# A change to a kernel

A Trainium2 kernel in raw Bass. Each change is traced through the code before it is run; then its result is given, and at the end why.

## The inputs

From the reference program:

~~~python
D_MODEL = 1024
BATCH = 1
SEQ = 1024
DEPTH = 2
SSM_HEADS = 16
SSM_HEAD_DIM = 64
SSM_INNER = SSM_HEADS * SSM_HEAD_DIM
SSM_GROUPS = 2
SSM_STATE = 128
SSM_CONV = 5
SSM_CHUNK = 128
SSM_XBC = SSM_INNER + 2 * SSM_GROUPS * SSM_STATE
POOL_WIDTH = D_MODEL
POOL_WINDOWS = (2, 4, 8, 16)
POOL_GROUP = POOL_WIDTH // len(POOL_WINDOWS)
EVEN_IN = SSM_INNER + SSM_XBC + 2 * SSM_HEADS + POOL_WIDTH
EVEN_MIX = SSM_INNER + POOL_WIDTH
ATT_HEADS = 8
ATT_HEAD_DIM = 64
ATT_BLOCK = 128
REL_BUCKETS = 32
REL_MAX_DIST = 128
FF = 2816
FF_CONV = 3
EPS = 1e-6
N_EVEN = (DEPTH + 1) // 2
N_ODD = DEPTH // 2
kernel_name = 'hybrid_ssd_pool_diffattn_encoder'
~~~

The reference program's inputs, by name, type and shape:

~~~text
x: float32 [1, 1024, 1024]
c: float32 [1, 1024]
norm_g: float32 [2, 4, 1024]
w_ada: float32 [2, 1024, 6144]
b_ada: float32 [2, 6144]
e_w_in: float32 [1, 1024, 3616]
e_conv_w: float32 [1, 5, 1536]
e_conv_b: float32 [1, 1536]
e_dt_bias: float32 [1, 2, 16]
e_a_log: float32 [1, 2, 16]
e_d_skip: float32 [1, 16]
e_ssm_norm: float32 [1, 1024]
e_pool_w: float32 [1, 4, 256, 256]
e_pool_scale: float32 [1, 1024]
e_w_out: float32 [1, 2048, 1024]
o_w_qkv: float32 [1, 1024, 3072]
o_lam_q1: float32 [1, 64]
o_lam_k1: float32 [1, 64]
o_lam_q2: float32 [1, 64]
o_lam_k2: float32 [1, 64]
o_subln: float32 [1, 128]
o_w_o: float32 [1, 1024, 1024]
rel_table: float32 [32, 8]
f_w_up: float32 [2, 1024, 5632]
f_conv_w: float32 [2, 3, 2816]
f_conv_b: float32 [2, 2816]
f_w_down: float32 [2, 2816, 1024]
~~~

## The kernel

This version passes the check below. Parts that the changes do not touch are left out, as marked.

~~~python
from contextlib import ExitStack
import numpy as np
import concourse.bass as bass
from concourse import mybir
P = 128
SEQ = 1024
D = 1024
KT = D // P
CH = SEQ // P
HALF = 512
SSM_HEADS, SSM_HEAD_DIM, SSM_GROUPS, SSM_STATE = 16, 64, 2, 128
HPG = SSM_HEADS // SSM_GROUPS
SSM_XBC = 1024 + 2 * SSM_GROUPS * SSM_STATE
POOL_WINDOWS = (2, 4, 8, 16)
ATT_HEADS, ATT_DH = 8, 64
FF = 2816
EPS = 1e-6
LAM_INIT = 0.8 - 0.6 * float(np.exp(-0.3))
MASKED = -float(2 ** 100)
STRIP = 2048 - P
F32 = mybir.dt.float32
F32R = mybir.dt.float32r
ALU = mybir.AluOpType
ACT = mybir.ActivationFunctionType
ds = bass.ds
P_BADA, P_C, P_SSMN, P_PSC, P_SUBLN = 0, 96, 104, 112, 120
P_NG, P_CW = 0, 64
P_FCW, P_FCB, P_CB = 0, 66, 110
U_DT, U_U, U_XS, U_Z = 0, 1, 9, 21
U_OUTB, U_OUTA = 29, 37
# ... lines 31 to 37 stand in the diff
    with ctx:
        base = (nc.sbuf_base + 31) // 32 * 32
        KB = 1024
        def at(name, kb, shape, dt=F32):
            return nc.alloc_sbuf_tensor_at(name, shape, dt, offset=base + int(kb * KB))
        def sem(name):
            return ctx.enter_context(nc.semaphore(name))
        X = at("x_res", 0, [P, KT, SEQ])
        Hh = at("h_hi", 32, [P, KT, SEQ], F32R)
        Hl = at("h_lo", 64, [P, KT, SEQ], F32R)
        Hf = at("h_unnormed", 32, [P, KT, SEQ])
        w_raw = at("w_raw", 96, [P, 2, 1024])
        w_hi = at("w_hi", 104, [P, 2, 1024], F32R)
        w_lo = at("w_lo", 112, [P, 2, 1024], F32R)
        AR = 120
        w_f = at("w_first", AR, [P, 2, 1024])
        sq_sum = at("square_sum", AR + 36.25, [P, SEQ])
        sq = at("squares", AR + 40.5, [P, 2, SEQ])
        O = at("mix_out", AR + 49, [P, KT, SEQ])
        xin = at("x_in", AR, [P, CH, D])
        rows = at("param_rows", AR + 32, [P, 4, P])
# ... lines 59 to 64 stand in the diff
        CPW = 1028
        cp = at("conv_in", AR + 64, [P, 2, CPW])
        ca = at("conv_acc", AR + 72.25, [P, 2, SEQ])
        UPW = 1040
        up = at("pool_in", AR, [P, 2, UPW])
        ta = at("pool_a", AR + 8.25, [P, 2, UPW])
        tb = at("pool_b", AR + 16.5, [P, 2, UPW])
        pg = at("pool_g", AR + 25, [P, 2, SEQ])
        pool_w = at("pool_w", AR + 33, [P, 8, 256])
        edge = at("pool_edge", AR + 41, [P, 4, 16])
        dt_row = at("dt_rows", AR + 42, [P, SEQ])
        MS = AR + 82
        ident = at("ident", MS, [P, P])
        ones = at("ones", MS + 0.5, [P, P])
        par = at("params", MS + 1, [P, 4, P])
        mods = at("mods", MS + 3, [P, 96])
        coef = at("coef", MS + 3.375, [P, 8, 8])
        cs_c = at("silu_c", MS + 3.625, [P, 8])
        std = at("std", MS + 3.6875, [P, 8])
        rs = at("rstd", MS + 3.75, [P, 8])
        eps = at("eps", MS + 3.8125, [P, 8])
        lamv = at("lam_v", MS + 3.875, [P, 8])
        ada_r = [at("ada_part0", AR + 80.25, [P, 256]), at("ada_part1", MS + 4.25, [P, 256])]
        nlam = at("neg_lam", MS + 3.9375, [P, 8])
        NR = ADA_END - ADA_START
        pick = at("pick_row", MS + 5.25, [P, 2 * NR - 1])
        SHIFTS = ((0, 3), (1, 0), (1, 3))
        bhl = at("shift_split", MS + 5.5625, [P, len(SHIFTS), KT, 2], F32R)
        cv = at("shift_product", MS + 5.75, [P, 2, 2])
        c_in = at("shift_in_out", MS + 5.78125, [P, 2])
        pG = ctx.enter_context(nc.psum_tensor("psum_gemm", [P, 2, 1024], F32))
        pM = ctx.enter_context(nc.psum_tensor("psum_misc", [P, 2, 1024], F32))
        def scratch(name, shape):
            return nc.dram_tensor(name, shape, F32, kind="Internal").ap()
        z_dram = scratch("z_scratch", [KT, P, SEQ])
        yp_dram = scratch("yp_scratch", [KT, P, SEQ])
        acc_dram = scratch("acc_scratch", [KT, P, SEQ])
        o_dram = scratch("o_scratch", [ATT_HEADS, P, SEQ])
        dt_dram = scratch("dt_scratch", [32, SEQ])
        f_dram = scratch("bias_scratch", [ATT_HEADS, 2048])
        skew_dram = scratch("skew_scratch", [ATT_HEADS, P, STRIP])
        x_dram = scratch("x_scratch", [KT, P, SEQ])
        act_dram = scratch("ffn_act_scratch", [FF // P, P, SEQ])
        s_xsp = sem("x_moved")
        X_OUT, X_BACK = 32, 48
        s_loaded = [sem("w_loaded0"), sem("w_loaded1")]
        s_hi, s_lo, s_used = sem("w_hi_done"), sem("w_lo_done"), sem("w_used")
        s_par, s_xin = sem("params_then_resident_loaded2"), [sem("x_then_resident_loaded0"), sem("x_then_resident_loaded1")]
        s_atl, s_lam, s_f, s_fc, s_fs = (sem("att_tables_then_resident_loaded3"), sem("lambda_steps"), sem("bias_rows_done"),
                                                  sem("bias_rows_copied"), sem("bias_saved"))
        s_lexp = sem("lambda_exp")
        s_ident = sem("pool_constants_done")
        s_tap = sem("conv_first_tap")
        s_parT, s_parC = sem("params_transposed"), sem("params_copied")
        s_cs = sem("silu_c_done")
        s_xT, s_xC = sem("x_transposed"), sem("x_copied")
        s_adaF = [sem(f"ada_first_then_piece_loaded{n}") for n in range(4)]
# ... lines 122 to 127 stand in the diff
        s_t1, s_nh, s_nlV, s_nlP = sem("scaled"), sem("norm_hi_done"), sem("norm_lo_dve"), sem("norm_lo_pool")
        s_resV = sem("residual_added")
        s_hf, s_pair, s_wf = sem("unnormed_done"), sem("first_pair_step"), sem("w_first_loaded")
        s_raw = sem("unnormed_copied")
        s_small = sem("dve_steps_done")
        AT_FIRST, AT_KQ = (11, 23), 19
        s_pconst = sem("pool_const_then_ffn_act_saved")
        s_evin = [sem("inproj_evacuated0"), sem("inproj_evacuated1")]
        s_win, s_edge, s_pg = sem("window_then_t3_sum"), sem("edges_done"), sem("pool_g_done")
        s_ypm, s_ype = sem("yp_product"), sem("yp_evacuated")
        s_yps = [sem("yp_saved0"), sem("yp_saved1")]
        s_dts = sem("dt_saved")
        s_cch, s_conv, s_silu = sem("conv_step"), sem("conv_done"), sem("silu_done")
        s_zs = [sem("z_saved0"), sem("z_saved1")]
        s_init = sem("pads_zeroed")
        def unit_src(w, kt0, nk, c0, cw):
            return w.rearrange("(k p) n -> p k n", p=P)[:, ds(kt0, nk), ds(c0, cw)]
        def load_unit(sp, u0, i, src):
            s, nk = u0 % 2, src.shape[1]
            if u0 >= 2:
                sp.wait_ge(s_lo, u0 - 1 + 2 * i)
            sp.dma_start(w_raw[:, s, :].rearrange("p (k c) -> p k c", k=nk), src).then_inc(s_loaded[s], 16)
        def split_hi(act, u0, i=0):
            s = u0 % 2
            act.wait_ge(s_loaded[s], 16 * (u0 // 2 + 1) + 16 * i)
            if u0 >= 2:
                act.wait_ge(s_used, u0 - 1 + 2 * i)
            act.activation(w_hi[:, s], w_raw[:, s], ACT.Copy).then_inc(s_hi, 1)
        def split_lo(dve, u0, i=0):
            s = u0 % 2
            dve.wait_ge(s_hi, u0 + 1 + 2 * i)
            dve.tensor_tensor(w_lo[:, s], w_raw[:, s], w_hi[:, s].bitcast(F32), ALU.subtract).then_inc(s_lo, 1)
        def gemm_tile(pe, u0, ps, nk=KT, cw=P, m=0, rh=None, rl=None, k_wait=None, ks=None):
            s = u0 % 2
            for k in ks or range(nk):
                if k_wait:
                    k_wait(k)
                wh = w_hi[:, s, k * cw + m * P:k * cw + m * P + P]
                wl = w_lo[:, s, k * cw + m * P:k * cw + m * P + P]
                for n in range(2):
                    o, c = ps[:, n * HALF:(n + 1) * HALF], slice(n * HALF, (n + 1) * HALF)
                    pe.matmul(o, wh, rh[:, k, c], start=(k == 0), stop=False)
                    pe.matmul(o, wh, rl[:, k, c], start=False, stop=False)
                for n in range(2):
                    o, c = ps[:, n * HALF:(n + 1) * HALF], slice(n * HALF, (n + 1) * HALF)
                    last = pe.matmul(o, wl, rh[:, k, c], start=False, stop=(k == nk - 1))
            return last
        KIND = "xOOXOXOXO"
        add_p = [sum({"x": 0, "O": 0, "X": 0}[c] for c in KIND[:e]) for e in range(10)]
        add_v = [sum({"x": KT - 1, "O": KT - 1, "X": KT - 1}[c] for c in KIND[:e]) for e in range(10)]
        splits = [sum(KIND[f] in "xX" or f == 1 for f in range(e)) for e in range(10)]
        LO_POOL = 0
        def o_squares_act(act, e, ready):
# ... lines 181 to 197 left out
        def sums_pe(pe, tile, first=True, last=True):
            for c in range(CH):
                mm = pe.matmul(pM[:, 1, c:c + 1], tile[:, c * P:(c + 1) * P], ones[:, 0:1],
                               start=(first and c == 0), stop=last, skip_group_check=True)
# ... lines 202 to 210 left out
        def std_act(act, e):
            act.wait_ge(s_squ, e + 1)
            act.activation(std[:, 0:8], pM[:, 1, 0:8], ACT.Sqrt, bias=eps[:, 0:1], scale=1.0 / D).then_inc(s_std, 1)
# ... lines 214 to 223 left out
        def shift_pe(pe, e, u, x):
            s = (u + x) % 2
            pe.wait_ge(s_lo, u + x + 1)
            for w in (w_hi, w_lo):
                for k in range(KT):
                    mm = pe.matmul(pG[:, 0, 2 * x:2 * x + 2], w[:, s, k * P:(k + 1) * P],
                                   bhl[:, e // 2 - 1, k], start=(w is w_hi and k == 0), stop=(w is w_lo and k == KT - 1),
                                   skip_group_check=True)
            mm.then_inc(s_used, 1)
        def shift_act(act, u):
            act.wait_ge(s_used, u + 2)
            act.activation(cv[:].rearrange("p x b -> p (x b)"), pG[:, 0, 0:4], ACT.Copy)
# ... lines 236 to 266 left out
        def residual(who, eng, e, g, a=None, u=None):
# ... lines 268 to 284 left out
            elif who == "act":
                std_act(eng, e)
                if not last:
                    shift_act(eng, u)
                    for k in range(KT):
                        eng.wait_ge(s_resV, res_v(e, k))
                        eng.activation(Hf[:, k], X[:, k], ACT.Copy, scale=a(k)).then_inc(s_hf, 1)
# ... lines 292 to 306 left out
        def norm(who, eng, e, src, a, b, between=None, after_first=None):
# ... lines 308 to 319 left out
            if who == "pe":
# ... lines 321 to 323 left out
                if e == 0:
                    eng.wait_ge(s_fc, 4)
                    for _ in range(4):
                        eng.matmul(pG[:, 1, HALF:], X[:, 0, 0:P], X[:, 0, 0:HALF], start=True, stop=True)
            elif who == "act":
                std_act(eng, e)
                between(eng)
                for k in range(KT):
# ... lines 332 to 339 left out
                    else:
                        eng.activation(Hh[:, k], O[:, k], ACT.Copy).then_inc(s_nh, 1)
# ... lines 342 to 375 left out
        def ada_owner(b):
            if b < ADA_START:
                return s_adaV, ADA_DVE.index(b) + 1
            return s_adaV, len(ADA_DVE) + b - ADA_START + 1
        def ada_src(eng, b):
            if b >= ADA_END:
                ge(eng, s_late[b % 2], 16 * ((b - ADA_END) // 2 + 1))
                return ada_wl[:, b % 2]
            if b < ADA_START:
                eng.wait_ge(s_adaF[b // 2], 16)
                return ada_w0[:, b // 2, :, (b % 2) * 256:(b % 2) * 256 + 256]
            eng.wait_ge(s_adaL[b % 2], 16 * ((b - ADA_START) // 2 + 1))
            return ada_w[:, b % 2]
        def ada_part(b):
            if b < ADA_START:
                return ada_w0[:, b // 2, 0, (b % 2) * 256:(b % 2) * 256 + 256]
            return ada_wl[:, b % 2, 0] if b >= ADA_END else ada_r[b % 2][:]
        def ada_dve(dve, b):
            w = ada_src(dve, b)
            n = 7 * (ada_owner(b)[1] - 1)
            for k in range(KT):
                c = cs_c[:, k:k + 1]
                if k:
                    dve.wait_ge(s_avc, n + k)
                if k == KT - 1 and ADA_START + 2 <= b < ADA_END:
                    dve.wait_ge(s_red, b - 1)
                if k == 0:
                    dve.tensor_scalar(w[:, 0], w[:, 0], c, None, ALU.mult).then_inc(s_avc, 1)
                elif k < KT - 1:
                    dve.scalar_tensor_tensor(w[:, 0], w[:, k], c, w[:, 0], ALU.mult, ALU.add).then_inc(s_avc, 1)
                else:
                    dve.scalar_tensor_tensor(ada_part(b), w[:, k], c, w[:, 0], ALU.mult, ALU.add).then_inc(s_adaV, 1)
        def ada_pe(pe, b):
            pe.wait_ge(*ada_owner(b))
            if b >= ADA_END:
                r = b - ADA_END
                pe.matmul(pG[0:NR, 0, 512:768], pick[:, NR - 1 - r:2 * NR - 1 - r], ada_part(b), start=(r == 0),
                          stop=(b == ADA_ALL - 1), skip_group_check=True).then_inc(s_red, 1)
                return
            if b >= ADA_START:
                r = b - ADA_START
                pe.matmul(pM[0:NR, 1, 512:768], pick[:, NR - 1 - r:2 * NR - 1 - r], ada_r[b % 2][:], start=(r == 0),
                          stop=(r == NR - 1), skip_group_check=True).then_inc(s_red, 1)
                return
            for m in range(2):
                last = pe.matmul(pM[:, 1, 512 + 2 * b + m:513 + 2 * b + m], ada_part(b)[:, m * P:(m + 1) * P],
                                 ones[:, 0:1], start=True, stop=True)
            last.then_inc(s_red, 1)
        def ada_load(sp, b):
            if b >= ADA_START + 2:
                sp.wait_ge(*ada_owner(b - 2))
            l, c = divmod(b * 256, 6 * D)
            sp.dma_start(ada_w[:, b % 2], unit_src(io["w_ada"][l], 0, 8, c, 256)).then_inc(s_adaL[b % 2], 16)
        w_in = io["e_w_in"][0]
        w_out = io["e_w_out"][0]
        def pool_tile(j):
            return 2 * (3 - j // 2) + j % 2
        def in_cols(u):
            if u < U_U:
                return 1024 + SSM_XBC + 32 - P
            if u < U_XS:
                return 1024 + SSM_XBC + 32 + pool_tile(u - U_U) * P
            if u < U_Z:
                return 1024 + (u - U_XS) * P
            return (u - U_Z) * P
        def ada_of(u):
            if u < U_U:
                return []
            if u < U_XS:
                return [ADA_START + u - U_U - 2] if u >= U_U + 2 else []
            if u < U_Z:
                b = ADA_XS + sum(ADA_IN_XS[:u - U_XS])
                return list(range(b, b + ADA_IN_XS[u - U_XS]))
            if u - U_Z < 5:
                return [ADA_Z + 2 * (u - U_Z), ADA_Z + 2 * (u - U_Z) + 1]
            return [ADA_Z + 10 + u - U_Z - 5] if u < U_OUTB - 1 else []
        block = ctx.enter_context(nc.Block())
        def sp_program(sp):
            n_par = 0
            def prow(tile, r0, ap):
                nonlocal n_par
                sp.dma_start(rows[r0:r0 + ap.shape[0], tile, :], ap).then_inc(s_par, 16)
                n_par += 1
            prow(0, P_BADA, io["b_ada"].rearrange("l (r c) -> (l r) c", c=P))
            prow(0, P_C, io["c"].rearrange("a (r c) -> (a r) c", c=P))
            prow(0, P_SSMN, io["e_ssm_norm"].rearrange("a (r c) -> (a r) c", c=P))
            prow(0, P_PSC, io["e_pool_scale"].rearrange("a (r c) -> (a r) c", c=P))
            prow(0, P_SUBLN, io["o_subln"])
            prow(1, P_NG, io["norm_g"].rearrange("l j (r c) -> (l j r) c", c=P))
            prow(1, P_CW, io["e_conv_w"][0].rearrange("j (r c) -> (j r) c", c=P))
            prow(2, P_FCW, io["f_conv_w"][0].rearrange("j (r c) -> (j r) c", c=P))
            prow(2, P_FCB, io["f_conv_b"].rearrange("l (r c) -> (l r) c", c=P))
            prow(2, P_CB, io["e_conv_b"].rearrange("a (r c) -> (a r) c", c=P))
            prow(3, P_FCW, io["f_conv_w"][1].rearrange("j (r c) -> (j r) c", c=P))
            assert n_par == 11
            sp.dma_start(onehot[:], io["bucket_onehot"]).then_inc(s_atl, 16)
# ... lines 472 to 481 stand in the diff
                        load_unit(sp, u, 0, unit_src(w_in, 0, 8, in_cols(u), P))
                sp.dma_start(ada_w0[:, n], unit_src(io["w_ada"][0], 0, 8, n * 512, 512)).then_inc(s_adaF[n], 16)
            sp.wait_ge(s_xC, KT)
            sp.wait_ge(s_fs, 16)
            sp.dma_start(pool_w[:], io["e_pool_w"][0].rearrange("g (k p) d -> p (g k) d", p=P)).then_inc(s_pconst, 16)
            sp.dma_start(edge[:], io["pool_edge"].rearrange("(o g) e -> o g e", o=1).to_broadcast([P, 4, 16])
                         ).then_inc(s_pconst, 16)
            load_unit(sp, 2, 0, unit_src(w_in, 0, 8, in_cols(2), P))
            sp.wait_ge(s_nlV, KT)
            for u in range(0, U_OUTB):
                if u + 3 < U_OUTB:
                    load_unit(sp, u + 3, 0, unit_src(w_in, 0, 8, in_cols(u + 3), P))
                elif u + 3 < U_OUTB + 2:
                    load_unit(sp, u + 3, 0, unit_src(w_out, 8, 8, (u + 3 - U_OUTB) * P, P))
                for b in ada_of(u + 1) if u + 1 < U_OUTB else ():
                    ada_load(sp, b)
                if U_XS <= u + 1 < U_Z and not ADA_IN_XS[u + 1 - U_XS]:
                    q = (u + 1 - U_XS) // 6 * 4
                    sp.dma_start(x_dram[q:q + 4].rearrange("k p s -> p k s"), X[:, q:q + 4]).then_inc(s_xsp, 16)
            stream_rest(sp)
        def stream_rest(sp):
            def pairs(u0, n, src):
                with sp.Fori(0, n // 2) as i:
                    for s in range(2):
                        load_unit(sp, u0 + s, i, src(2 * i + s))
            pairs(U_OUTB + 2, 6, lambda j: unit_src(w_out, 8, 8, (j + 2) * P, P))
            pairs(U_OUTA, 8, lambda j: unit_src(w_out, 0, 8, j * P, P))
            ffn_stream(sp, 0, U_FFN0)
            wq = io["o_w_qkv"][0]
            ge(sp, s_wl, RING)
            for v in range(3 * ATT_HEADS):
                if v == 2:
                    ge(sp, s_pp, RING - 1)
                    load_first(sp, 4, U_ATT, [unit_src(wq, 0, 8, c * P, P) for c in (8, 0)])
                if v == 4:
                    sp.wait_ge(s_resV, res_v(4, KT - 1))
                    sp.dma_start(x_dram.rearrange("k p s -> p k s"), X[:]).then_inc(s_xsp, 16)
                h, j = v // 3, v % 3
                load_unit(sp, U_ATT + v, 0, unit_src(wq, 0, 8, (h + 8 * (1, 0, 2)[j]) * P, P))
            for j in range(8):
                if j == 4:
                    sp.wait_ge(s_xsp, X_BACK + 16)
                    sp.wait_ge(s_ol, 2 * KT)
                    sp.dma_start(X[:], x_dram.rearrange("k p s -> p k s")).then_inc(s_xsp, 16)
                load_unit(sp, U_WO + j, 0, unit_src(io["o_w_o"][0], 0, 8, j * P, P))
            ffn_stream(sp, 1, U_FFN1)
        def ffn_stream(sp, layer, u0):
            L = layer
            wu, wd = io["f_w_up"][L], io["f_w_down"][L]
            def up_src(x, t):
                return unit_src(wu, 0, 8, x * FF + t * P, P)
            def store(t):
# ... lines 534 to 585 left out
                if x == 128:
                    store(21)
                    for m in (10, 11) if L else ():
                        load_piece(m)
                if x == 113:
                    ge(sp, s_wl, RING * L + 7 * 16 + 6)
                    ge(sp, s_ps, 4 * (PAIRS * L + 17))
                    for r in range(4):
                        load_resident(r)
                if 120 <= x < 116 + len(PIECES) and not (L and x in (126, 127)):
                    load_piece(x - 116)
                if x == 119:
                    ge(sp, s_wl, RING * L + 7 * 17 + 6)
                    ge(sp, s_ps, 4 * (PAIRS * L + 18))
                    for m in range(4):
                        load_piece(m)
                for r in range(4, 44):
                    if r not in range(22, 26) and res_step(r - 4) == x:
                        load_resident(r)
                if x == 135:
                    ge(sp, s_xf, 48 * L + 16)
                    ge(sp, s_pp, RING * L + 7 * 17 + 3)
                    n = KT if L else 4
                    sp.dma_start(X[:, 0:n], x_dram[0:n].rearrange("k p s -> p k s")).then_inc(s_xf, 16)
                m = x - RING_UP
                for n, step in enumerate(LATE_AT):
                    if not L and m == step:
                        late_load(sp, ADA_END + n)
                if not L and m == LATE_END:
                    ge(sp, s_red, ADA_ALL + 1)
                    sp.dma_start(X[:, 4:KT], x_dram[4:KT].rearrange("k p s -> p k s")).then_inc(s_xf, 16)
                if x == 150:
                    for r in range(22, 26):
                        load_resident(r)
        def setup_pool(pool):
            pool.memset(ident[:], 0.0).then_inc(s_ident, 1)
            pool.memset(ones[:], 1.0).then_inc(s_ident, 1)
            pool.memset(eps[:], EPS).then_inc(s_ident, 1)
            pool.memset(pick[:], 0.0).then_inc(s_ident, 1)
            pool.wait_ge(s_ident, 4)
            pool.memset(pick[:, NR - 1:NR], 1.0).then_inc(s_ident, 1)
            pool.affine_select(out=ident[:], in_=ident[:], compare_op=ALU.not_equal, fill=1.0, base=0,
                               pattern=[[-1, P]], channel_multiplier=1).then_inc(s_ident, 1)
            pool.wait_ge(s_fc, 4)
            pool.dma_start(f_dram, frow[:]).then_inc(s_fs, 16)
            pool.wait_ge(s_small, 1)
        PR = (121, 124, 122, 66)
        def setup_pe(pe):
            pe.wait_ge(s_ident, 6)
            pe.wait_ge(s_par, 16 * 11)
            for t in range(4):
                last = pe.transpose(pM[:, 0, t * P:t * P + PR[t]], rows[0:PR[t], t, :], ident[0:PR[t], 0:PR[t]])
            last.then_inc(s_parT, 1)
# ... lines 639 to 670 stand in the diff
                dve.tensor_copy(par[:, t, 0:PR[t]], pM[:, 0, t * P:t * P + PR[t]]).then_inc(s_parC, 1)
            dve.wait_ge(s_atl, 96)
            lv = lamv[0:64, 0:4].rearrange("p (a b) -> p a b", b=2)
            dve.tensor_tensor(lamv[0:64, 4:6], lv[:, :, 0], lv[:, :, 1], ALU.mult).then_inc(s_lam, 1)
            dve.wait_ge(s_lexp, 1)
            dve.scalar_tensor_tensor(nlam[:, 0:1], nlam[:, 2:3], -LAM_INIT, nlam[:, 1:2], ALU.add, ALU.subtract
                                     ).then_inc(s_lam, 1)
# ... lines 678 to 687 stand in the diff
            for k in range(1, KT):
                if k >= 2:
# ... lines 690 to 717 stand in the diff
            dve.wait_ge(s_mods, 1)
            scale_coef(dve, 0, 0)
            dve.wait_ge(s_small, 1)
        def scale_coef(dve, layer, half):
            m = mods[:, layer * 48 + half * 24 + 8:layer * 48 + half * 24 + 16]
            g = par[:, 1, P_NG + layer * 32 + half * 16:P_NG + layer * 32 + half * 16 + 8]
            dve.scalar_tensor_tensor(coef[:, layer * 4 + half * 2], m, 1.0, g, ALU.add, ALU.mult).then_inc(s_small, 1)
        def gate_coef(dve, layer, half):
            m = mods[:, layer * 48 + half * 24 + 16:layer * 48 + half * 24 + 24]
            g = par[:, 1, P_NG + layer * 32 + half * 16 + 8:P_NG + layer * 32 + half * 16 + 16]
            dve.tensor_tensor(coef[:, layer * 4 + half * 2 + 1], m, g, ALU.mult).then_inc(s_small, 1)
        def ev_in_wait(pe, q, i=0):
            if q >= 2:
                pe.wait_ge(s_evin[q % 2], q // 2 + i)
        def inproj_pe(pe):
            def unit(u, hook=None):
                pe.wait_ge(s_lo, u + 1)
                ev_in_wait(pe, u)
                gemm_tile(pe, u, pG[:, u % 2], rh=Hh, rl=Hl, k_wait=hook).then_inc(s_used, 1)
            def pool_product(n):
                pe.wait_ge(s_pg, 2 * (n + 1))
                g = 3 - n
                for m in range(2):
                    for n in range(2):
                        q = 4 * (3 - g) + 2 * m + n
                        if q >= 3:
                            pe.wait_ge(s_ype, q - 2)
                        for k in range(2):
                            last = pe.matmul(pM[:, (q % 3) // 2, (q % 3) % 2 * HALF:(q % 3) % 2 * HALF + HALF],
                                             pool_w[:, 2 * g + k, m * P:(m + 1) * P],
                                             pg[:, k, n * HALF:(n + 1) * HALF], start=(k == 0), stop=(k == 1))
                        last.then_inc(s_ypm, 1)
            def hook_of(u):
                def hook(k):
                    if k == 4:
                        for b in ada_of(u - 2)[0 if U_XS <= u - 2 < U_Z else 1:]:
                            ada_pe(pe, b)
                    if k == 5 and u == U_XS:
                        pool_product(3)
                    if k == 7 and not U_XS <= u - 1 < U_Z:
                        for b in ada_of(u - 1)[:1]:
                            ada_pe(pe, b)
                    if U_Z <= u < U_Z + 4 and k in (2, 6):
                        xs_turn(pe, 2 * (u - U_Z) + k // 6)
                    if u == U_Z + 4 and k == 2:
                        dt_turn(pe)
                    if u == U_Z + 6 and k == 5:
                        cumsum_pe(pe)
                return hook
            pe.wait_ge(s_fc, 4)
            for q in range(2):
                pe.wait_ge(s_lo, q + 1)
# ... lines 770 to 786 left out
            for b in ada_of(U_OUTB - 2)[1:]:
                ada_pe(pe, b)
        def inproj_act(act):
            act.wait_ge(s_used, 1)
            act.activation(dt_row[96:128, :], pG[96:128, 0, :], ACT.Copy).then_inc(s_evin[0], 1)
            split_hi(act, 2)
            def yp_evac(q):
# ... lines 794 to 798 left out
                act.activation(t[:, m, n * HALF:(n + 1) * HALF],
                               pM[:, (q % 3) // 2, (q % 3) % 2 * HALF:(q % 3) % 2 * HALF + HALF], ACT.Copy,
                               scale=par[:, 0, P_PSC + 2 * g + m:P_PSC + 2 * g + m + 1]).then_inc(s_ype, 1)
            act.wait_ge(s_init, 4)
            for j in range(8):
# ... lines 804 to 808 left out
                act.activation(up[:, j % 2, 8:8 + SEQ], pG[:, u % 2], ACT.Copy).then_inc(s_evin[u % 2], 1)
# ... lines 810 to 819 left out
            for j in range(12):
# ... lines 821 to 823 left out
                act.activation(cp[:, s, 2:2 + SEQ], pG[:, u % 2], ACT.Copy).then_inc(s_evin[u % 2], 1)
# ... lines 825 to 829 left out
                act.activation(ca[:, s], cp[:, s, 0:SEQ], ACT.Identity, bias=par[:, 2, P_CB + j:P_CB + j + 1],
                               scale=par[:, 1, P_CW + j:P_CW + j + 1]).then_inc(s_tap, 1)
                if j:
                    silu(j - 1)
            for j in range(8):
# ... lines 835 to 847 left out
                if j == 7:
                    act.wait_ge(s_cs2, 2)
                    act.activation(T2[0:32, :], pM[0:32, 0], ACT.Copy).then_inc(s_T2h, 1)
# ... lines 851 to 853 left out
        def inproj_dve(dve):
# ... lines 855 to 864 left out
            for j in range(8):
# ... lines 866 to 869 left out
                for b in ada_of(u)[:1 if j >= 4 else 2]:
                    ada_dve(dve, b)
# ... lines 872 to 881 left out
                for b in ada_of(u)[1 if j >= 4 else 2:]:
                    ada_dve(dve, b)
            for j in range(12):
# ... lines 885 to 892 left out
                for b in ada_of(u):
                    ada_dve(dve, b)
            for j in range(8):
# ... lines 896 to 905 left out
                for b in ada_of(U_Z + j):
                    ada_dve(dve, b)
# ... lines 908 to 987 left out
        def late_load(sp, b):
# ... lines 989 to 993 left out
            sp.dma_start(ada_wl[:, b % 2], unit_src(io["w_ada"][l], 0, 8, c, 256)).then_inc(s_late[b % 2], 16)
# ... lines 995 to 1074 left out
        def ssd_loads(pool):
            pool.wait_ge(s_silu, 12)
            pool.dma_start(dtT[:], dt_dram).then_inc(s_sdl, 16)
            pool.dma_start(dskip[:], io["e_d_skip"].to_broadcast([P, 16])).then_inc(s_sdl, 16)
            pool.dma_start(dtb[:], io["e_dt_bias"].rearrange("a b c -> a (b c)").to_broadcast([P, 32])).then_inc(s_sdl, 16)
            pool.dma_start(alog[:], io["e_a_log"].rearrange("a b c -> a (b c)").to_broadcast([P, 32])).then_inc(s_sdl, 16)
# ... lines 1081 to 1122 left out
        def cumsum_pe(pe):
# ... lines 1124 to 1129 left out
            pe.matmul(pM[:, 0, 512:768], ones[:], aS[:], start=True, stop=True).then_inc(s_cs2, 1)
# ... lines 1131 to 1154 left out
        def xs_copy(act, c):
# ... lines 1156 to 1158 left out
            act.activation(xS[:, c], pM[:, 0], ACT.Copy).then_inc(s_xsc[c % 2], 1)
        def softplus_act(act):
            act.wait_ge(s_sp, 2)
            act.activation(sp_[:, 2], sp_[:, 1], ACT.Exp, scale=-1.0).then_inc(s_spe, 1)
# ... lines 1163 to 1169 left out
        def scores_act(act, g):
            act.wait_ge(s_bt, g + 2)
            act.activation(Gm[:, g], pM[:, 1 - g], ACT.Copy).then_inc(s_gm, 1)
# ... lines 1173 to 1371 left out
        def off_act(act):
            for k in range(KT):
# ... lines 1374 to 1377 left out
                act.activation(Hh[:, k], yp_in[:, k], ACT.Copy).then_inc(s_oh, 1)
            for j in range(8):
# ... lines 1380 to 1383 left out
                act.activation(acc_o[:], outb_ps(j), ACT.Copy).then_inc(s_evb, 1)
# ... lines 1385 to 1493 left out
        def outa_act(act):
            act.wait_ge(s_used, U_OUTA)
            for k in range(KT):
                act.wait_ge(s_yz, k + 1)
                act.activation(Hh[:, k], O[:, k], ACT.Copy, scale=ssm_norm(k)).then_inc(s_nh, 1)
# ... lines 1499 to 1505 left out
            act.activation(row_f[:], pM[:, 1], ACT.Copy).then_inc(s_rowc, 1)
# ... lines 1507 to 1607 left out
        s_gl, s_pl, s_rl, s_as = s_adaL, s_adaF, [*s_xin, s_par, s_atl], s_pconst
        START = {id(s): n for s, n in ((s_wh, 32), (s_wl, 16), (s_pp, 16), (s_cb, 16), (s_mul, 16), (s_th, 2), (s_rh, 4),
                                       (s_s1, 4), (s_c11, 8), (s_tr, 7), (s_tlV, 7), (s_rlV, 7), (s_dev, 7), (s_ps, 7),
                                       (s_tlO, 7), (s_rlP, 14), (s_t3, 20), (s_as, 32), (s_par, 176), (s_atl, 96), *((s, 224) for s in s_gl),
                                       (s_late[0], 15), (s_late[1], 14), *((s, 16) for s in (*s_pl, *s_xin)))}
# ... lines 1613 to 1628 left out
        def ring_hi(act, L, idx):
# ... lines 1630 to 1641 left out
            act.activation(Ah[:, idx % 7, 0:src.shape[1]], src, ACT.Copy).then_inc(s_wh, 1)
# ... lines 1643 to 1662 left out
        def res_hi(act, L, r):
            res_free(act, L, r)
            ge(act, s_rl[r % 4], 16 * (11 * L + r // 4 + 1))
            act.activation(resident(r % 22)[0], res_raw[:, r % 4], ACT.Copy).then_inc(s_rh, 1)
# ... lines 1667 to 1673 left out
        def x_turn(pe, n):
# ... lines 1675 to 1678 left out
            if n >= 2:
                ge(pe, s_xC, KT + n - 1)
# ... lines 1681 to 1683 left out
        def x_copy(act, n):
            ge(act, s_xT, KT + n + 1)
            act.activation(x_t[:, n], pG[:, n % 2].rearrange("p (c q) -> p c q", c=CH), ACT.Copy).then_inc(s_xC, 1)
        def gate_row_pe(pe):
            ge(pe, s_xC, 2 * KT)
# ... lines 1689 to 1694 left out
        def ffn_pe(pe, L, u0):
# ... lines 1696 to 1703 left out
            def product(idx, bank, right, ks, start, stop):
                slot = idx % 7
                ge(pe, s_wl, RING * L + idx + 1)
                for n, k in enumerate(ks):
                    bh, bl = right(k)
                    for w, b in ((Ah, bh), (Ah, bl), (Al, bh)):
                        mm = pe.matmul(bank, w[:, slot, n * P:(n + 1) * P], b, start=(start and n == 0 and w is Ah and b is bh),
                                       stop=(stop and n == len(ks) - 1 and w is Al), skip_group_check=True)
# ... lines 1712 to 1760 left out
            for m, (u, q) in enumerate(PIECES):
# ... lines 1762 to 1777 left out
                if not L and m - 4 in LATE:
                    ada_pe(pe, ADA_END + LATE.index(m - 4))
# ... lines 1780 to 1787 left out
        def ffn_first_act(act, L, u0):
            ge(act, s_init, 10 + 4 * L)
            ge(act, s_pair, KT * (2 * L + 1))
            act.activation(gp[:, 1:1 + SEQ], pG[:, 0], ACT.Copy).then_inc(s_gev, 1)
            act.activation(v_raw[:], pG[:, 1], ACT.Copy).then_inc(s_raw, 1)
        def ffn_act(act, L, u0):
            b = mod_of(L, 3)
            def gate(t):
# ... lines 1796 to 1798 left out
                act.activation(gate_in(t)[:, 1:1 + SEQ], pG[:, 0], ACT.Copy).then_inc(s_gev, 1)
            def value(t):
# ... lines 1801 to 1803 left out
                act.activation(val[:], pG[:, 1], ACT.Copy).then_inc(s_vev, 1)
# ... lines 1805 to 1814 left out
            act.activation(T1h[:], O[:, 0:4, HI_], ACT.Copy).then_inc(s_th, 1)
# ... lines 1816 to 1832 left out
            act.activation(T4h, O[:, 4:8, LO_], ACT.Copy).then_inc(s_th, 1)
# ... lines 1834 to 1836 left out
            for x in range(RING):
                p, i = divmod(x, 7)
                g = PAIRS * L + p
                if x < RING_UP and i == 0:
# ... lines 1841 to 1843 left out
                    act.activation(s1_t[:], BANKS["a"], ACT.Copy).then_inc(s_s1, 1)
                if x < RING_UP and i == 4:
                    ge(act, s_pp, RING * L + x + 1)
                    act.activation(gp[:, 1:1 + HALF], BANKS["a"], ACT.Copy).then_inc(s_c11, 1)
# ... lines 1848 to 1859 left out
                if L and s == 47:
                    ge(act, s_R, 9)
                    ge(act, s_as, 16 * 44)
                    act.activation(g_row[:], pG[:, 0], ACT.Copy).then_inc(s_raw, 1)
# ... lines 1864 to 1866 left out
                for k in range(KT):
# ... lines 1868 to 1870 left out
                    if L:
                        act.activation(pG[:, 0], O[:, k], ACT.Square, accum_out=ss[:, k:k + 1]).then_inc(s_sq, 1)
                        ge(act, s_sq, KT * 8 + k + 1)
                        act.activation(std[:, k:k + 1], ss[:, k:k + 1], ACT.Sqrt, bias=eps[:, 0:1], scale=1.0 / D
# ... lines 1875 to 1885 left out
        def ffn_dve(dve, L, u0):
# ... lines 1887 to 1983 left out
            for x in range(RING):
# ... lines 1985 to 2008 left out
                if not L and m in LATE:
                    ada_dve(dve, ADA_END + LATE.index(m))
# ... lines 2011 to 2028 left out
        def finish(dve, c):
            ge(dve, s_dev, 16 + 8 + c + 1)
            if c == 0:
                ge(dve, s_raw, 5)
                ge(dve, s_xC, 2 * KT)
# ... lines 2034 to 2131 left out
        def att_first_act(act):
            act.wait_ge(s_pair, 2 * KT)
            for j in range(2):
                act.activation(t_kq[j][:], pG[:, 1 - j], ACT.Copy, scale=(1.0, -ATT_DH ** -0.5)[j]).then_inc(s_raw, 1)
# ... lines 2136 to 2144 left out
        def att_pe(pe):
# ... lines 2146 to 2187 left out
            def av(g):
# ... lines 2189 to 2194 left out
                for c in range(CH):
                    pe.matmul(o, aT[:, i, 0, c], v_hl[:, h % 2, c], start=(c == 0), stop=False, skip_group_check=True)
                    mm = pe.matmul(o[:, 0:P], aT[:, i, 1, c], v_hl[:, h % 2, c, 0], start=False, stop=(c == CH - 1),
                                   skip_group_check=True)
# ... lines 2199 to 2244 left out
        def att_act(act):
            def kq_hi(h, j, n):
                group_done(act, h, j, n)
                c = slice(n * HALF, (n + 1) * HALF)
                act.activation(qk[h % 2][(2, 0)[j]][:, c], bank(h, j, n), ACT.Copy, scale=(1.0, -ATT_DH ** -0.5)[j]
                               ).then_inc(s_kqh, 1)
            def v_copy(h, n):
# ... lines 2252 to 2256 left out
                act.activation(v_t[:, n * HALF:(n + 1) * HALF], bank(h, 2, n), ACT.Copy).then_inc(s_vt, 1)
# ... lines 2258 to 2260 left out
            def probs(g):
                s8 = g % 8
                for m in range(2):
                    act.wait_ge(s_add, 2 * g + m + 1)
                    t = E0[:, g % 3] if m == 0 else E1[:, g % 2]
                    act.activation(t, t, ACT.Exp, bias=mn[:, s8, m:m + 1], scale=-1.0, accum_out=sums[:, s8, m:m + 1]
                                   ).then_inc(s_pe, 1)
            def a_hi(g):
# ... lines 2269 to 2271 left out
                act.activation(aT[:, g % 2, 0], pG[:, 1].rearrange("p (c q) -> p c q", c=CH), ACT.Copy).then_inc(s_aTh, 1)
            def o_part(g):
# ... lines 2274 to 2277 left out
                act.activation(o_p[:, i], pG[:, 0, 256 * i + P:256 * i + 2 * P], ACT.Copy, scale=inv[:, g % 8, 0:1]
# ... lines 2279 to 2283 left out
            def o_std(h):
                act.wait_ge(s_osq, CH * (h + 1))
                act.activation(o_sd[:, h % 2], o_ss[:, h % 2], ACT.Sqrt, bias=eps[:, 0:1], scale=1.0 / P).then_inc(s_osd, 1)
            def v_hi(h):
                act.wait_ge(s_vT, h + 1)
                act.activation(v_hl[:, h % 2, :, 0], pG[:, 1].rearrange("p (c e) -> p c e", c=CH), ACT.Copy
                               ).then_inc(s_vh, 1)
            def o_copy(h):
                act.wait_ge(s_oT, h + 1)
                act.activation(v_t[:], pG[:, 1], ACT.Copy, scale=nlam[:, 4:5]).then_inc(s_oe, 1)
# ... lines 2294 to 2335 left out
        def o_hi(act, k):
            act.wait_ge(s_ord[k == 6], 16)
            act.activation(Hh[:, k], o_raw[:, k], ACT.Copy).then_inc(s_oh, 1)
        def att_dve(dve):
# ... lines 2340 to 2345 left out
            def add_bias(g):
                h, b = g // CH, g % CH
                for m in range(2):
# ... lines 2349 to 2356 left out
                    dve.tensor_tensor_reduce(out=t, in0=pM[:, m],
                                             in1=strip[h % 2][:, (CH - 1 - b) * P:(CH - 1 - b) * P + SEQ], scale=1.0,
# ... lines 2359 to 2475 left out
        def wo_act(act):
            act.wait_ge(s_oT, ATT_HEADS)
            act.activation(Hh[:, LAST], pG[:, 1], ACT.Copy, scale=nlam[:, 4:5]).then_inc(s_oh, 1)
# ... lines 2479 to 2563 left out
def shape_tables():
# ... lines 2565 to 2569 left out
    onehot = (np.arange(32)[:, None] == bucket[None, :]).astype(np.float32)
# ... lines 2571 to 2575 left out
    return {"bucket_onehot": onehot, "pool_edge": edge}
def kernel(**inputs):
# ... lines 2578 to 2580 left out
    arrays, io = {}, {}
    for name, a in [(n, inputs[n]) for n in _INS] + list(shape_tables().items()):
        a = np.ascontiguousarray(a)
        arrays[f"in_{name}"] = a
        io[name] = nc.dram_tensor(f"in_{name}", a.shape, mybir.dt.from_np(a.dtype), kind="ExternalInput").ap()
    out = nc.dram_tensor("out_0", (1, SEQ, D), F32, kind="ExternalOutput").ap()
    build(nc, io, out)
    r = _run(nc, [arrays], core_ids=[0])
    return r.results[0]["out_0"]
~~~

## The check

Each version is built for the chip and then run in the instruction-level simulator with its race detector on. The run must end, and the outputs must be finite and agree with the reference within bounds. A version can fail by a data race, a semaphore race, a deadlock, NaN or inf, wrong values, a read of memory that it has not written, or a refusal by the build. The simulator fills memory that was never written with NaN and refuses most reads of bytes that still belong to an earlier tile. The race detector takes semaphore waits and drains, with what follows from them, as order. Queue order serves between TensorE's matmuls and transposes, except in the row-tile case below; on another engine it does not order a compute instruction's write after an earlier compute instruction's read, whatever the distance. It also counts as data races, when nothing orders them, two engines on one PSUM bank and 32-partition quadrant, reads included; two matmuls from different row tiles of one tiling mode into one bank and quadrant; and two Pool instructions in which different Q7 cores both read or both write the same 16 partitions, the cores being counted from each operand's start partition. A wait on an engine's compute instruction covers its earlier compute instructions. Most reads of SBUF or PSUM bytes last written under another tensor's name are refused, padding included.

## Change 1, to the kernel above

~~~diff
--- before.py
+++ after.py
@@ -31,7 +31,7 @@
 U_FFN0, U_ATT, U_WO, U_FFN1 = 45, 53, 77, 85
 PAIR_LAG = 2
 ADA_START, ADA_XS, ADA_Z, ADA_END, ADA_ALL = 8, 14, 24, 36, 48
-ADA_PE, ADA_DVE = (0, 1, 2, 4), (3, 5, 6, 7)
+ADA_PE, ADA_DVE = (0, 1, 2, 4, 6), (3, 5, 7)
 ADA_IN_XS = (1, 1, 1, 1, 1, 0, 1, 1, 1, 1, 1, 0)
 def build(nc, io, out):
     ctx = ExitStack()
@@ -59,6 +59,7 @@
         onehot = at("onehot", AR + 34, [32, 2048])
         frow = at("bias_rows", AR + 34, [ATT_HEADS, 2048])
         relt = at("rel_table", AR + 42, [32, ATT_HEADS])
+        ada_row = at("ada_rows_first", AR + 25, [P, 5 * 256])
         xbc = at("xbc_T", AR, [P, 12, SEQ])
         ada_w = at("ada_w", AR + 48, [P, 2, 8, 256])
         ada_w0 = at("ada_w_first", 32, [P, ADA_START // 2, 8, 512])
@@ -122,6 +123,7 @@
         s_adaL, s_mods = [sem("ada_then_pair_loaded0"), sem("ada_then_pair_loaded1")], sem("mods_done")
         s_adaV, s_avc = sem("ada_batch_dve"), sem("ada_step_dve")
         s_red = sem("ada_part_summed")
+        s_arow, s_arowC = sem("ada_row_done"), sem("ada_row_copied")
         s_sq, s_squ, s_std, s_rs, s_R = sem("squared"), sem("squares_summed"), sem("std_done"), sem("rstd_done"), sem("rstd_rows")
         s_addV = sem("square_added")
         s_nt = sem("norm_shifted")
@@ -472,10 +474,6 @@
             sp.dma_start(relt[:], io["rel_table"]).then_inc(s_atl, 16)
             for n, nm in enumerate(("o_lam_q1", "o_lam_k1", "o_lam_q2", "o_lam_k2")):
                 sp.dma_start(lamv[0:64, n:n + 1], io[nm].rearrange("a (d o) -> (a d) o", o=1)).then_inc(s_atl, 16)
-            for n in range(2):
-                sp.dma_start(xin[:, :, n * HALF:(n + 1) * HALF],
-                             io["x"][0].rearrange("(c p) d -> p c d", p=P)[:, :, n * HALF:(n + 1) * HALF]
-                             ).then_inc(s_xin[n], 16)
             for n in range(ADA_START // 2):
                 if n == 3:
                     for u in range(2):
@@ -639,32 +637,32 @@
             pe.wait_ge(s_lam, 1)
             pe.matmul(pG[:, 0, 0:2], ones[0:64, :], lamv[0:64, 4:6], start=True, stop=True).then_inc(s_f, 1)
             pe.wait_ge(s_lexp, 1)
-            pe.wait_ge(s_atl, 96)
-            for n in range(4):
-                pe.matmul(pG[0:8, n // 2, (n % 2) * HALF:(n % 2) * HALF + HALF], relt[:], onehot[:, n * HALF:(n + 1) * HALF],
-                          start=True, stop=True).then_inc(s_f, 1)
             for j in range(KT):
                 if j % 4 == 0:
                     pe.wait_ge(s_xin[j // 4], 16)
-                if j < 2:
-                    pe.wait_ge(s_fc, 2 * j + 2)
-                else:
+                if j >= 2:
                     pe.wait_ge(s_xC, j - 1)
                 for c in range(CH):
                     last = pe.transpose(pG[:, j % 2, c * P:(c + 1) * P], xin[:, c, j * P:(j + 1) * P], ident[:])
                 last.then_inc(s_xT, 1)
             pe.wait_ge(s_cs, 1)
-            for b in (0, 1):
-                ada_direct_pe(pe, b)
+            pe.wait_ge(s_xC, KT)
+            for n in range(3):
+                ada_row_pe(pe, n)
             pe.wait_ge(s_addV, KT - 1)
             sums_pe(pe, O[:, 0])
-            ada_direct_pe(pe, 2)
         def setup_act(act):
+            for n in range(2):
+                act.dma_start(xin[:, :, n * HALF:(n + 1) * HALF],
+                              io["x"][0].rearrange("(c p) d -> p c d", p=P)[:, :, n * HALF:(n + 1) * HALF]
+                              ).then_inc(s_xin[n], 16)
             act.wait_ge(s_parC, 4)
             act.activation(cs_c[:], par[:, 0, P_C:P_C + 8], ACT.Silu).then_inc(s_cs, 1)
             act.wait_ge(s_f, 1)
             act.activation(nlam[:, 1:3], pG[:, 0, 0:2], ACT.Exp).then_inc(s_lexp, 1)
             x_squares_act(act, lambda k: act.wait_ge(s_xC, k + 1))
+            for n in range(3):
+                ada_row_act(act, n)
         def setup_dve(dve):
             dve.wait_ge(s_parT, 1)
             for t in range(4):
@@ -678,10 +676,6 @@
             dve.wait_ge(s_parC, 4)
             dve.tensor_scalar(nlam[:, 4:5], par[:, 0, P_SUBLN:P_SUBLN + 1], 1.0 - LAM_INIT, None, ALU.mult
                               ).then_inc(s_lam, 1)
-            for n in range(4):
-                dve.wait_ge(s_f, n + 2)
-                dve.tensor_scalar(frow[:, n * HALF:(n + 1) * HALF], pG[0:8, n // 2, (n % 2) * HALF:(n % 2) * HALF + HALF],
-                                  -1.0, None, ALU.mult).then_inc(s_fc, 1)
             for j in range(KT):
                 dve.wait_ge(s_xT, j + 1)
                 dve.tensor_copy(X[:, j], pG[:, j % 2]).then_inc(s_xC, 1)
@@ -690,28 +684,56 @@
                     dve.wait_ge(s_addV, k - 1)
                 add_squares(dve, 0, 0, k, s_addV)
             ada_dve(dve, ADA_DVE[0])
-        def ada_direct_pe(pe, b):
-            w = ada_src(pe, b)
+        def ada_row_ps(n):
+            return pG[0:1, 1, 0:256] if n == 3 else pG[0:1, 0, n % 4 * 256:(n % 4 + 1) * 256]
+        def ada_row_pe(pe, n):
+            w = ada_src(pe, ADA_PE[n])
+            for k in range(KT):
+                last = pe.matmul(ada_row_ps(n), cs_c[:, k:k + 1], w[:, k], start=(k == 0), stop=(k == KT - 1),
+                                 skip_group_check=True)
+            last.then_inc(s_arow, 1)
+        def ada_row_act(act, n):
+            act.wait_ge(s_arow, max(n + 1, 2))
+            act.activation(ada_row[0:1, n * 256:(n + 1) * 256], ada_row_ps(n), ACT.Copy).then_inc(s_arowC, 1)
+        def ada_turn_pe(pe, n):
+            b = ADA_PE[n]
+            pe.wait_ge(s_arowC, n + 1)
             for m in range(2):
-                for k in range(KT):
-                    last = pe.matmul(pM[:, 1, 512 + 2 * b + m:513 + 2 * b + m], w[:, k, m * P:(m + 1) * P], cs_c[:, k:k + 1],
-                                     start=(k == 0), stop=(k == KT - 1), skip_group_check=True)
+                last = pe.matmul(pM[:, 1, 512 + 2 * b + m:513 + 2 * b + m],
+                                 ada_row[0:1, n * 256 + m * P:n * 256 + (m + 1) * P], ones[0:1, 0:1], start=True, stop=True,
+                                 skip_group_check=True)
             last.then_inc(s_red, 1)
         def ada_first_pe(pe):
-            for b in range(3, ADA_START):
-                if b in ADA_PE:
-                    ada_direct_pe(pe, b)
-                else:
-                    ada_pe(pe, b)
+            ada_row_pe(pe, 3)
+            pe.wait_ge(s_atl, 96)
+            pe.wait_ge(s_arowC, 4)
+            for n in range(4):
+                if n >= 2:
+                    pe.wait_ge(s_fc, n - 1)
+                pe.matmul(pG[0:8, 1, (n % 2) * HALF:(n % 2) * HALF + HALF], relt[:], onehot[:, n * HALF:(n + 1) * HALF],
+                          start=True, stop=True).then_inc(s_f, 1)
+            for n in range(3):
+                ada_turn_pe(pe, n)
+            ada_pe(pe, ADA_DVE[0])
+            ada_row_pe(pe, 4)
+            ada_turn_pe(pe, 3)
+            ada_pe(pe, ADA_DVE[1])
+            ada_turn_pe(pe, 4)
+            ada_pe(pe, ADA_DVE[2])
         def first_split_act(act):
+            ada_row_act(act, 3)
+            for n in range(4):
+                act.wait_ge(s_f, n + 2)
+                act.activation(frow[:, n * HALF:(n + 1) * HALF], pG[0:8, 1, (n % 2) * HALF:(n % 2) * HALF + HALF], ACT.Copy,
+                               scale=-1.0).then_inc(s_fc, 1)
             split_hi(act, 0)
             split_hi(act, 1)
+            ada_row_act(act, 4)
         def first_mods_dve(dve):
             ada_dve(dve, ADA_DVE[1])
-            ada_dve(dve, ADA_DVE[2])
             for u in range(2):
                 split_lo(dve, u)
-            ada_dve(dve, ADA_DVE[3])
+            ada_dve(dve, ADA_DVE[2])
             dve.wait_ge(s_red, ADA_START)
             dve.wait_ge(s_parC, 4)
             dve.tensor_tensor(mods[:, 0:16], pM[:, 1, 512:528], par[:, 0, 0:16], ALU.add).then_inc(s_mods, 1)
~~~

### Trace

1. Hunks in order.
 - `ADA_PE` becomes (0,1,2,4,6) and `ADA_DVE` becomes (3,5,7).
 - New SBUF name `ada_row` at AR+25, 5 KiB. New semaphores `s_arow`, `s_arowC`.
 - The two `xin` DMAs leave SP and open `setup_act`.
 - `setup_pe` drops the four bias-row matmuls and the `s_fc` waits of j=0,1. It gains a wait on `s_xC` KT and row products 0..2 in pG.
 - `setup_act` gains row copies 0..2. `setup_dve` loses the `frow` writes.
 - `ada_direct_pe` is replaced by row products plus K=1 turns into pM columns. The bias rows move to `ada_first_pe` and `first_split_act`. `first_mods_dve` has one batch fewer.

2. Batches and counts. Do all eight columns pairs still get written? Turns 0..4 cover b=0,1,2,4,6, and `ada_pe` covers 3,5,7. Each adds one to `s_red`, total 8, as `dve.wait_ge(s_red, ADA_START)` asks. `ada_owner` gives 1,2,3 for the DVE batches, and b=8 gives len(ADA_DVE)+1 = 4. `n = 7*(owner-1)` follows the same index, so `s_avc` goes 0,7,14,21 without a gap. The later test `s_red >= b-1` counts batches, which is unchanged.

3. `ada_row` bytes AR+25..AR+30 lie inside `xin` (AR..AR+32), chunks c=6 and 7. Can a copy overwrite `xin` while a transpose reads it? Copy 0 waits `s_arow >= 2`; that product follows all 64 transposes on TensorE and its `s_xC` KT wait. The bytes are free. `up`, `ta`, `tb` end by AR+24.625. `pg` at AR+25 is filled from in-projection units that TensorE issues after the turns if `ada_first_pe` precedes `inproj_pe`; the product's evacuation carries the order.

4. Early pG use. The lambda matmul writes pG[:,0,0:2] and ScalarE's Exp reads it. The removed `s_fc` waits used to protect j=0 and j=1. TensorE still has `pe.wait_ge(s_lexp, 1)` before the loop, so j=0 may overwrite bank 0; j=1 takes banks 2 and 3, which have no earlier reader now. From j=2, `s_xC >= j-1` frees the slot. `s_xin[0]`, `s_xin[1]` still get one increment of 16 each, from ScalarE's queue, a legal HWDGE issuer. The DMAs wait on nothing, and their bytes are first used here.

5. Row products. n=0 is bank 0 columns 0:256, n=1 bank 0 columns 256:512, n=2 bank 1, n=3 `pG[0:1,1,0:256]` bank 2, n=4 bank 0 again. Does ScalarE read bank 0 while TensorE writes n=1? `max(n+1, 2)` makes copy 0 wait for both. Copy 2 waits 3. Does product 4 collide with copies 0 or 1? TensorE has passed `s_arowC >= 4`. The start flag of n=1 clears n=0's bits in bank 0, but n=0 is complete by then, and clearing bits leaves data (the Trainium skill, PSUM page). Shapes: lhsT [128,1], rhs [128,256], output [1,256].

6. Turns. lhsT is ada_row[0:1, 128 columns], rhs is ones[0:1,0:1], output [128,1], at the same columns 512+2b+m as before. `s_arowC >= n+1` orders write before read under the name `ada_row`. Each output is one start/stop matmul, so a bit clear in the bank costs nothing. All operands start at partition 0, and sums use columns 0:8, a different bank.

7. Bias rows. n=0 bank 2 and n=1 bank 3 after `s_arowC >= 4`, when copy 3 of bank 2 is finished. n=2 waits `s_fc >= 1`, n=3 waits `s_fc >= 2`. ScalarE's read n waits `s_f >= n+2`; the lambda matmul gave the first count, so the last reaches 5. `frow` chunk n overwrites `onehot` chunk n on partitions 0:8 only after matmul n has read it. `-1.0` scale on Copy gives the old value. `relt` and `onehot` are guarded by `s_atl` 96.

8. Who could disturb AR+34..AR+42 during this longer life? `sq_sum` and `sq` overlap it, but the first norm's sum is taken from O[:,0] at AR+49, which suggests squares in O. The body of `x_squares_act` is left out. `pool_w` at AR+33 is loaded after `s_fs` 16, which needs `s_fc` 4 and so the last `onehot` read. `dt_row` at AR+42 over `relt` is written after `s_used`, later still.

9. Deadlock around `s_fc` 4. ScalarE now produces it after `std_act`, from its `between(eng)`, and it needs TensorE's `ada_first_pe`. `norm` on TensorE has `eng.wait_ge(s_fc, 4)` for e == 0. If `ada_first_pe` ran after that wait, the run would hang. The three lines just before it are left out; they sit where a `between` call would go, and nothing printed puts the call later. SP waits `s_fs` only after units 0, 1 and all `ada_w0` pieces are issued. Pool waits `s_fc` and then `s_small`, neither of which depends on a later Pool step in the printed lines.

10. Rest of the chain. ScalarE: copy 3, four `frow`, splits 0 and 1, copy 4. TensorE: product 3, bias rows, turns 0..2, batch 3, product 4, turn 3, batch 5, turn 4, batch 7. Turn 4 needs copy 4, which needs only the weight loads. DVE: batch 5, split_lo 0/1 on `s_hi`, batch 7. No cycle appears. `ada_dve` in place writes only its own half of a 512-column piece, so TensorE's reads of 2, 4 and 6 are disjoint from 3, 5 and 7.

11. Next users of pG. The warm-up writes bank 3 after `s_fc` 4, so the last `frow` read is finished. In-projection unit 0 writes bank 0; turn 4's `s_arowC >= 5` on TensorE shows copy 4 of bank 0 finished. The `Hh`/`Hl` bytes under `ada_w0` need the coefficients, which need `s_red` 8.

12. Space: `ada_row` lies within used bytes. Two more semaphores count against the 256 on the core, of which some are reserved; the total cannot be formed here. The forecast is a pass. The riskiest new access is the `ada_row` write over `xin`, closed by `s_arow >= 2` behind the transposes; the remaining doubt is the unseen place of `ada_first_pe` before the `s_fc` wait.

Verdict before the run: it passes the check (chance of passing: 80 in 100).

### Result

The version passed the check. It also gave the right result on a Trainium2 chip.

## Why change 1 passed

A near version failed with a data race:

~~~text
PsumBankConflict: PSUM bank conflict (core 0): Activation READ(psum_gemm) and the earlier PE WRITE(psum_gemm) both use PSUM bank 0, partitions 0-31, and nothing orders them: the earlier instruction is PE instruction #85 and engine Activation is only synchronized with PE instructions through #77.
Prior Instruction I-1590 :  PE Matmult out=[dt.float32@psum_gemm_set+256:[[2048, 1], [1, 256]]] in=[dt.float32@ada_w_first_68_set+3840:[[16384, 128], [1, 256]], dt.float32@silu_c_83_set+7:[[8, 128], [1, 1]]] start_tensor_calc=False stop_tensor_calc=True tile_size=(128, 32) tile_position=(0, 0)  update:S[ada_row_done]++1
[cut]
~~~

From that version to this one:

~~~diff
--- before.py
+++ after.py
@@ -686,5 +686,5 @@
             ada_dve(dve, ADA_DVE[0])
         def ada_row_ps(n):
-            return pM[0:1, 1, 768:1024] if n == 4 else pG[0:1, 0, n * 256:(n + 1) * 256]
+            return pG[0:1, 1, 0:256] if n == 3 else pG[0:1, 0, n % 4 * 256:(n % 4 + 1) * 256]
         def ada_row_pe(pe, n):
             w = ada_src(pe, ADA_PE[n])
@@ -694,5 +694,5 @@
             last.then_inc(s_arow, 1)
         def ada_row_act(act, n):
-            act.wait_ge(s_arow, n + 1)
+            act.wait_ge(s_arow, max(n + 1, 2))
             act.activation(ada_row[0:1, n * 256:(n + 1) * 256], ada_row_ps(n), ACT.Copy).then_inc(s_arowC, 1)
         def ada_turn_pe(pe, n):
@@ -707,4 +707,5 @@
             ada_row_pe(pe, 3)
             pe.wait_ge(s_atl, 96)
+            pe.wait_ge(s_arowC, 4)
             for n in range(4):
                 if n >= 2:
~~~

The place most likely to break is bank 0 of `psum_gemm`. In this version row products 0 and 1 both land there (`pG[0:1, 0, 0:256]` and `256:512`), while ScalarE copies product 0 out.

`act.wait_ge(s_arow, max(n + 1, 2))` holds copy 0 until both products are done. Product 2 lies in bank 1, and product 4 returns to bank 0 only after TensorE has passed `pe.wait_ge(s_arowC, 4)`.

The near version had `s_arow, n + 1`. Its message names the write at `psum_gemm_set+256`, 256 columns wide, with `update:S[ada_row_done]++1`: the last matmul of product 1. ScalarE was synchronized through #77, and #85 lies 8 (`KT`) matmuls later, so the read is copy 0 (the read's columns are not printed).

The near version also put product 3 in bank 1 beside product 2, and product 4 in `pM`'s last bank, where turns and `ada_pe` write. The likely conflict in `pM`'s last bank was not run to a message. Product 3 is now in bank 2, and the added wait orders its copy before bias-row matmul 0 writes bank 2.

The rule: two engines on one PSUM bank and quadrant must be ordered, even on disjoint columns. The PSUM skill page states it, disjoint columns included; the message reports one case on bank 0, partitions 0-31.

The trace in hindsight. The forecast was right. Step 5 decided it: `max(n+1, 2)` keeps copy 0 off bank 0 during product 1, and step 7 closed bank 2.

Step 10 is false in "which needs only the weight loads". Copy 4 waits `s_arow >= 5`. Product 4 is issued after `ada_pe(pe, ADA_DVE[0])`, so copy 4 also needs DVE batch 3, and before that the bias rows and turns 0..2. No cycle follows.

Step 8 rested on the left-out body of `x_squares_act`. Step 9 guessed where TensorE calls `ada_first_pe`. The pass settles that the run does not hang there, and that no race on those squares was found.

To carry over. When small matmul results are packed into one PSUM bank and another engine copies them out one by one, check that each copy waits for every matmul into that bank and quadrant, and that the next write there waits for the copy. Disjoint columns do not help.
